# A change to a kernel

A Trainium2 kernel in Tile for eight cores. Each change is traced through the code before it is run; then its result is given, and at the end why.

## The inputs

From the reference program:

~~~python
D_MODEL = 2048
BATCH = 1
SEQ = 512
DEPTH = 1
SGU_WIDTH = D_MODEL // 2
SGU_CHUNK = 128
SGU_GROUPS = 8
SGU_GROUP_DIM = SGU_WIDTH // SGU_GROUPS
HY_WIDTH = D_MODEL // 2
HY_ORDER = 2
HY_SHORT = 3
HY_EMB = 33
HY_BANDS = (HY_EMB - 1) // 2
HY_FILTER_HIDDEN = 64
HY_DIRS = 2
HY_DECAY_TARGET = 1e-2
HY_FAST_DECAY = 0.3
HY_SLOW_DECAY = 1.5
HY_FILTER_INIT_SCALE = 0.05
N_BRANCHES = 2
D_FF = 4 * D_MODEL
IN_WIDTH = 2 * SGU_WIDTH + (HY_ORDER + 1) * HY_WIDTH + N_BRANCHES * D_MODEL
N_MOD = 6
DEEPNORM_ALPHA = (2.0 * DEPTH) ** 0.25
DEEPNORM_BETA = (8.0 * DEPTH) ** -0.25
LN_EPS = 1e-5
kernel_name = "hybrid_gmlp_hyena_deepnorm_adaln_block"
~~~

## The kernel

This version passes the check below. Parts that the changes do not touch are left out, as marked.

~~~python
import math
import ml_dtypes
import numpy as np
import concourse.bass as bass
import concourse.tile as tile
from concourse import mybir
BF = mybir.dt.bfloat16
F32 = mybir.dt.float32
ACT = mybir.ActivationFunctionType
ALU = mybir.AluOpType
AX = mybir.AxisListType
GROUPS = [list(range(8))]
AXES = ("core_a", "core_b", "hbm")
L = 512
ALPHA = 2.0 ** 0.25
EPS = 1e-5
# ... lines 17 to 38 left out
def _split3(a):
    a = a.astype(np.float32)
    hi = a.astype(ml_dtypes.bfloat16)
    r = a - hi.astype(np.float32)
    mid = r.astype(ml_dtypes.bfloat16)
    lo = (r - mid.astype(np.float32)).astype(ml_dtypes.bfloat16)
# ... lines 45 to 47 left out
def _constants():
# ... lines 49 to 51 left out
    half = 2 * np.pi / 1024 * np.outer(t + 0.5, k + 0.5)
    full = 2 * np.pi / 1024 * np.outer(t, k + 0.5)
    dft = np.stack([_tiles(np.cos(half)), _tiles(np.sin(half))], 1).astype(bf)
    kdft = np.stack([_tiles(np.cos(full)), _tiles(-np.sin(full))], 1).astype(bf)
    tl = np.linspace(0.0, 1.0, L, dtype=np.float32)[:, None]
    omega = (2.0 * math.pi * np.arange(L, dtype=np.float32)[:, None] / L).astype(np.float32)
    bands = np.linspace(1e-4, 15, 16, dtype=np.float32)[None, :]
    feats = np.concatenate([tl, np.cos(bands * omega), -np.sin(bands * omega)], -1).astype(np.float32)
    feats = np.stack([p.T for p in _split3(feats)], 1)
    lo, hi = math.log(1e-2) / 1.5, math.log(1e-2) / 0.3
    deltas = np.abs(np.linspace(lo, hi, 1024, dtype=np.float32))
    win = (np.exp(-tl * deltas) / 512.0).astype(bf)
    eye = np.eye(128, dtype=np.float32)
# ... lines 65 to 76 stand in the diff
        def acc(name):
            return pp.tile([128, 512], F32, name=name, tag="acc", bufs=3)
        def ch(name):
            return pp.tile([128, 512], F32, name=name, tag="ch", bufs=3)
        turn = [0]
        def any_acc(name):
            turn[0] += 1
            return (acc, ch)[turn[0] % 2](name)
        def sm(name, shape=(128, 512), dt=F32):
            return pp.tile(list(shape), dt, name=name, tag="sm", bufs=2)
        def block(outs_, n, name):
# ... lines 88 to 93 stand in the diff
                send(cc, 0, dst, src, cc.shared_outs[0], pat)
        crow = T([2, 128], BF, "crow")
        s.dma_start(out=crow[:], in_=I["c"][0, :].rearrange("(a b) -> a b", b=128))
        xt = T([128, 4, 256], BF, "xt", tag="z0")
        s.dma_start(out=xt[:], in_=I["x"][0].rearrange("(n p) d -> p n d", p=128))
        badar = T([96, 128], BF, "badar")
        s.dma_start(out=badar[:], in_=I["b_ada"][0, :].rearrange("(a b) -> a b", b=128))
        eye = T([128, 128], BF, "eye")
        dma(out=eye[:], in_=K["eye"][:, :])
        wada1 = T([128, 2, 4096], BF, "wada1", tag="RD")
# ... lines 104 to 119 stand in the diff
        win = wina[:, 0:16 * 640].rearrange("p (k g c) -> p k g c", k=16, c=128)
        wgt = wina[:, 16 * 640:16 * 1152].rearrange("p (g k c) -> p g k c", g=2, c=256)
        wiv = I["w_in"][0]
        w5 = wiv[:, 0:5120].rearrange("d (g c) -> d g c", c=1024)
        w4 = wiv[:, 5120:9216].rearrange("(k p) (g c) -> p g k c", p=128, c=2048)
        KS = [2 * r + j for j in range(2) for r in range(8)]
        def load_win(k):
            dma(out=win[:, k], in_=w5[k * 128:(k + 1) * 128, :, bass.ds(pid * 128, 128)])
        for k in KS[:5]:
            load_win(k)
        w3 = T([64, 4, 128], BF, "w3", tag="a1")
        dma(out=w3[:], in_=I["hy_w3"][0].rearrange("h (g c) -> h g c", c=1024)[:, :, bass.ds(pid * 128, 128)])
        wind = T([128, 4, 128], BF, "wind", tag="a2")
        dma(out=wind[:], in_=K["win"][:, :].rearrange("(n p) c -> p n c", p=128)[:, :, bass.ds(pid * 128, 128)])
        skr = T([1, 2, 128], BF, "skr")
        dma(out=skr[:], in_=I["hy_skip"][:, :, :])
        ct = T([128, 16384], BF, "ct")
        xall = ct[:, 0:8192].rearrange("p (r j f) -> p r j f", r=8, j=2)
        wo = ct[:, 8192:12288].rearrange("p (k c) -> p k c", c=256)
        gt = ct[:, 12288:14336].rearrange("p (n a c) -> p n a c", n=4, c=128)
# ... lines 140 to 142 left out
        dft = et[:, 4096:8192].rearrange("p (i n f) -> p i n f", i=2, n=4)
# ... lines 144 to 146 left out
        xto = T([128, 2, 512], BF, "xto")
        for j in range(2):
            p = sm(f"pxt{j}", (128, 512), BF)
            for n in range(4):
                pe.transpose(p[:, n * 128:(n + 1) * 128], xt[:, n, j * 128:(j + 1) * 128], eye[:])
            v.tensor_copy(xto[:, j, :], p[:])
        pc = sm("pc", (128, 2), BF)
        pe.transpose(pc[:, 0:2], crow[:], eye[0:2, 0:2])
# ... lines 155 to 164 stand in the diff
            v.tensor_copy(part[:], pm[:, 0:n])
            return part
# ... lines 167 to 177 stand in the diff
            send(cc, 0, mala[:], mpa[:], so[0], "R p f -> S p R f")
            for j in range(2):
                send(cc, 1 + j, xall[:, :, j, :], xto[:, j, :], xall[:, :, j, :], "R p f -> S p R f")
# ... lines 181 to 201 stand in the diff
        small.append(lambda: dma(out=lbrb[:], in_=I["sgu_ln_b"][:, :]))
        sbrb = T([1, 128], BF, "sbrb")
        small.append(lambda: dma(out=sbrb[:], in_=I["sgu_b"][0]))
        for k in KS[5:]:
            load_win(k)
            if small:
                small.pop(0)()
        dma(out=kdft, in_=K["kdft"][:, :, :, :])
        dma(out=dft, in_=K["dft"][:, :, :, :])
        for g in range(2):
            for q in range(2):
                dma(out=wgt[:, g, 8 * q:8 * q + 8, :], in_=w4[:, g, 8 * q:8 * q + 8, bass.ds(pid * 256, 256)])
                if small:
                    small.pop(0)()
        while small:
            small.pop(0)()
        lrow = T([32, 128], BF, "lrow")
        dma(out=lrow[0:16, :], in_=I["ln1_g"][0, :].rearrange("(a b) -> a b", b=128))
# ... lines 220 to 242 stand in the diff
            return y
# ... lines 244 to 383 stand in the diff
        vm2 = T([128, 4], F32, "vm2")
        v.tensor_tensor(vm2[:], vs[:, 0:4], vs[:, 0:4], ALU.mult)
        v.tensor_tensor(vm2[:], vs[:, 4:8], vm2[:], ALU.subtract)
        vr = T([128, 4], F32, "vr")
        v.tensor_scalar(vm2[:], vm2[:], EPS, None, ALU.add)
        s.activation(vm2[:], vm2[:], ACT.Sqrt)
        v.reciprocal(vr[:], vm2[:])
# ... lines 391 to 441 stand in the diff
                p = acc(f"pa{h}{j}")
# ... lines 443 to 449 stand in the diff
                for j in range(2):
                    mix = T([128, 256], BF, f"mix{h}{j}", tag=f"b{2 * h + j}")
                    p = ch(f"pbh{h}{j}")
                    for k in range(8):
                        pe.matmul(p[:, 0:256], wbb[:, k, j * 128:(j + 1) * 128], yall[1][:, k, hs], start=(k == 0), stop=(k == 7))
                    tb = T([128, 256], F32, f"tb{j}", tag=("a2", "a4")[j])
                    v.tensor_tensor(tb[:], p[:, 0:256], gates[1][j][:, hs], ALU.mult)
                    v.tensor_tensor(mix[:], tb[:], ta[:, j, hs], ALU.add)
# ... lines 458 to 488 stand in the diff
                st = T([1, 2, 512], BF, f"st{h}")
# ... lines 490 to 501 stand in the diff
        rstd = T([128, 512], F32, "rstd", tag="z1")
        std = T([128, 512], F32, "std", tag="z2")
        var = T([128, 512], F32, "var", tag="q0")
        gb = T([128, 8, 2], F32, "gb")
# ... lines 506 to 570 stand in the diff
            for n in range(4):
                p = any_acc(f"pm2{n}")
                fo = fall[n // 2][:, :, :, (n % 2) * 128:(n % 2) * 128 + 128]
# ... lines 574 to 579 stand in the diff
                v.scalar_tensor_tensor(r2[:], p[:, 0:256], rst2[:, n:n + 1], g2b[:], ALU.mult, ALU.mult)
                v.tensor_tensor(r2[:], r2[:], base[:, n, :], ALU.add)
                v.tensor_reduce(s2[:, 0:1], r2[:], AX.X, ALU.add)
                s.activation(r2s[:], r2[:], ACT.Square, accum_out=s2[:, 1:2])
                send(cc, n, sall[:, n], s2[:], sall[:, n], "R p f -> S p R f")
                m2 = T([128, 4], F32, f"m2_{n % 2}")
                v.tensor_reduce(m2[:, 0:2], sall[:, n].rearrange("p r f -> p f r"), AX.X, ALU.add)
                v.tensor_scalar(m2[:, 0:2], m2[:, 0:2], 1.0 / 2048.0, None, ALU.mult)
                v.tensor_tensor(m2[:, 2:3], m2[:, 0:1], m2[:, 0:1], ALU.mult)
                v.tensor_tensor(m2[:, 2:3], m2[:, 1:2], m2[:, 2:3], ALU.subtract)
                v.tensor_scalar(m2[:, 2:3], m2[:, 2:3], EPS, None, ALU.add)
                s.activation(m2[:, 2:3], m2[:, 2:3], ACT.Sqrt)
                v.reciprocal(m2[:, 3:4], m2[:, 2:3])
                v.scalar_tensor_tensor(r2[:], r2[:], m2[:, 0:1], l2r[:, 0, :], ALU.subtract, ALU.mult)
                yo = T([128, 256], BF, f"yo{n % 2}", tag=f"b{2 + n % 2}")
                v.scalar_tensor_tensor(yo[:], r2[:], m2[:, 3:4], l2r[:, 1, :], ALU.mult, ALU.add)
                send(cc, 4 + n, oall[:, n], yo[:], oall[:, n], "R p f -> S p R f")
                dma(out=out[0][n * 128:(n + 1) * 128, :], in_=oall[:, n].rearrange("p r c -> p (r c)"))
~~~

## The check

Each version is built for the chip and then run in the instruction-level simulator with its race detector on. The run must end, and the outputs must be finite and agree with the reference within bounds. A version can fail by a data race, a semaphore race, a deadlock, NaN or inf, wrong values, a read of memory that it has not written, or a refusal by the build. The simulator fills memory that was never written with NaN and refuses most reads of bytes that still belong to an earlier tile. Tile gives a tile its slot at its first write; tiles of one tag take their slots in the order in which the code first writes them, while other ready work may be reordered; a deadlock over slots is found when the kernel is built. The race detector takes semaphore waits and drains, with what follows from them, as order. Queue order serves between TensorE's matmuls and transposes, except in the row-tile case below; on another engine it does not order a compute instruction's write after an earlier compute instruction's read, whatever the distance. It also counts as data races, when nothing orders them, two engines on one PSUM bank and 32-partition quadrant, reads included; two matmuls from different row tiles of one tiling mode into one bank and quadrant; and two Pool instructions in which different Q7 cores both read or both write the same 16 partitions, the cores being counted from each operand's start partition. A wait on an engine's compute instruction covers its earlier compute instructions. Most reads of SBUF or PSUM bytes last written under another tensor's name are refused, padding included.

## Change 1, to the kernel above

~~~diff
--- before.py
+++ after.py
@@ -65,12 +65,23 @@
     return dict(dft=dft, kdft=kdft, feats=np.ascontiguousarray(feats), win=win, eye=eye.astype(bf))
 def kernel(tc, ins, outs):
     nc = tc.nc
-    v, s, pe = nc.vector, nc.scalar, nc.tensor
+    class Ordered:
+        def __init__(self, eng, names):
+            self.eng, self.names = eng, names
+        def __getattr__(self, n):
+            f = getattr(self.eng, n)
+            if n not in self.names:
+                return f
+            return lambda *a, **k: tc.keep_in_program_order(f(*a, **k))
+    v = Ordered(nc.vector, ("tensor_copy", "tensor_tensor", "tensor_scalar", "scalar_tensor_tensor", "tensor_reduce",
+                            "reciprocal", "memset"))
+    s = Ordered(nc.scalar, ("activation", "copy", "dma_start"))
+    pe = Ordered(nc.tensor, ("matmul", "transpose"))
     K = {n: nc.inline_tensor(a, name="const_" + n) for n, a in _constants().items()}
     I = {n: a for n, a in ins.items()}
     out = outs[0]
     pid = nc.sync.partition_id()
-    dma = nc.sync.dma_start
+    dma = Ordered(nc.sync, ("dma_start",)).dma_start
     with tc.sbuf_pool(name="sb", bufs=1) as sb, tc.psum_pool(name="ps", bufs=1) as pp:
         def T(shape, dt=F32, name=None, tag=None):
             return sb.tile(list(shape), dt, name=name, tag=tag or name)
@@ -88,6 +99,7 @@
             return tc.collective(replica_groups=GROUPS, shared_outs=outs_, sems=n, stream=name)
         def send(cc, i, dst, src, sync, pat):
             inc = cc.remote_dma_broadcast_einops(dst, src, remote_sem=cc.sems[i], repeat=pat)
+            tc.keep_in_program_order(cc.last_trigger)
             cc.wait_inc(cc.sems[i], inc, acquire=[sync])
         def xchg(dst, src, pat, name):
             with block([dst], 1, name) as cc:
@@ -104,16 +116,16 @@
         wav = I["w_ada"][0].rearrange("(j p) c -> p j c", p=128)
         for i in range(4):
             dma(out=wada1[:, :, i * 1024:(i + 1) * 1024], in_=wav[:, :, i * 1024:(i + 1) * 1024])
-        NB = 40
-        rows = T([NB, 128], BF, "rows")
+        rowsa = T([21, 128], BF, "rowsa")
+        rowsb = T([15, 128], BF, "rowsb")
+        rowsf = T([3, 64], BF, "rowsf")
         bv = I["b_in"][0, :]
         feats = T([33, 3, 512], BF, "feats", tag="SZ")
         dma(out=feats[:], in_=K["feats"][:, :, :])
         w1 = T([33, 64], BF, "w1")
         dma(out=w1[:], in_=I["hy_w1"][0])
-        v.memset(rows[:], 0.0)
-        for j, n in ((37, "hy_b1"), (38, "hy_b2"), (39, "hy_freq")):
-            dma(out=rows[j:j + 1, 0:64], in_=I[n][:, :])
+        for j, n in enumerate(("hy_b1", "hy_b2", "hy_freq")):
+            dma(out=rowsf[j:j + 1, :], in_=I[n][:, :])
         w2r = T([64, 64], BF, "w2r")
         dma(out=w2r[:], in_=I["hy_w2"][0])
         wina = T([128, 16 * 1152], BF, "wina", tag="RB")
@@ -155,10 +167,12 @@
         csil = T([128, 2], BF, "csil")
         s.activation(csil[:], pc[:, 0:2], ACT.Silu)
         mods = T([128, 96], F32, "mods")
-        def modpart(lo, hi, wsl, nm):
+        def modpart(lo, hi, wsl, nm, mid=(-1, None)):
             n = hi - lo
             pm = sm("pm" + nm)
             for q in range(n):
+                if q == mid[0]:
+                    mid[1]()
                 for j in range(2):
                     pe.matmul(pm[:, q:q + 1], wsl(j, q), csil[:, j:j + 1], start=(j == 0), stop=(j == 1))
             part = T([128, n], F32, "mpart" + nm)
@@ -167,11 +181,12 @@
         def modsum(al, lo, hi):
             v.tensor_reduce(mods[:, lo:hi], al.rearrange("p r f -> p f r"), AX.X, ALU.add)
             v.tensor_tensor(mods[:, lo:hi], mods[:, lo:hi], badc[:, lo:hi], ALU.add)
-        mpa = modpart(0, 32, lambda j, q: wada1[:, j, q * 128:(q + 1) * 128], "a")
         pb = sm("pb", (128, 96), BF)
-        pe.transpose(pb[:], badar[:], eye[0:96, 0:96])
         badc = T([128, 96], F32, "badc")
-        v.tensor_copy(badc[:], pb[:])
+        def bias():
+            pe.transpose(pb[:], badar[:], eye[0:96, 0:96])
+            v.tensor_copy(badc[:], pb[:])
+        mpa = modpart(0, 32, lambda j, q: wada1[:, j, q * 128:(q + 1) * 128], "a", (24, bias))
         mala = T([128, 8, 32], F32, "mala", tag="mal")
         with block([mala[:], xall], 3, "in") as cc:
             so = cc.shared_outs
@@ -181,21 +196,21 @@
         v.tensor_copy(win[0:1, 10:16:2, 0, 0:1], mpa[0:1, 0:3].unsqueeze(2))
         v.tensor_copy(win[0:1, 1:16:2, 0, 0:1], mpa[0:1, 0:8].unsqueeze(2))
         small = []
-        small.append(lambda: dma(out=rows[0:5, :], in_=bv[0:5120].rearrange("(g c) -> g c", c=1024)[:, bass.ds(pid * 128, 128)]))
+        small.append(lambda: dma(out=rowsa[0:5, :], in_=bv[0:5120].rearrange("(g c) -> g c", c=1024)[:, bass.ds(pid * 128, 128)]))
         for t in range(3):
-            small.append(lambda t=t: dma(out=rows[9 + 3 * t:12 + 3 * t, :],
+            small.append(lambda t=t: dma(out=rowsa[9 + 3 * t:12 + 3 * t, :],
                          in_=I["hy_conv_w"][0, t, :].rearrange("(g c) -> g c", c=1024)[:, bass.ds(pid * 128, 128)]))
-        small.append(lambda: dma(out=rows[18:21, :], in_=I["hy_conv_b"][0, :].rearrange("(g c) -> g c", c=1024)[:, bass.ds(pid * 128, 128)]))
+        small.append(lambda: dma(out=rowsa[18:21, :], in_=I["hy_conv_b"][0, :].rearrange("(g c) -> g c", c=1024)[:, bass.ds(pid * 128, 128)]))
         vbr = T([1, 128], BF, "vbr")
         small.append(lambda: dma(out=vbr[:], in_=bv[1024:2048][bass.ds(pid * 128, 128)].unsqueeze(0)))
         for g in range(2):
-            small.append(lambda g=g: dma(out=rows[5 + 2 * g:7 + 2 * g, :],
+            small.append(lambda g=g: dma(out=rowsa[5 + 2 * g:7 + 2 * g, :],
                          in_=bv[5120 + 2048 * g:7168 + 2048 * g][bass.ds(pid * 256, 256)].rearrange("(a b) -> a b", b=128)))
-        small.append(lambda: dma(out=rows[21:22, :], in_=I["sgu_ln_g"][:, :]))
-        small.append(lambda: dma(out=rows[22:24, :], in_=I["b_o"][0, :].rearrange("(a b) -> a b", b=128)))
+        small.append(lambda: dma(out=rowsb[0:1, :], in_=I["sgu_ln_g"][:, :]))
+        small.append(lambda: dma(out=rowsb[1:3, :], in_=I["b_o"][0, :].rearrange("(a b) -> a b", b=128)))
         for j, n in ((24, "ln1_g"), (26, "ln1_b")):
-            small.append(lambda j=j, n=n: dma(out=rows[j:j + 2, :], in_=I[n][0, bass.ds(pid * 256, 256)].rearrange("(a b) -> a b", b=128)))
-        small.append(lambda: dma(out=rows[28:36, :], in_=I["b_m1"][0, :].rearrange("(a b) -> a b", b=128)))
+            small.append(lambda j=j, n=n: dma(out=rowsb[j - 21:j - 19, :], in_=I[n][0, bass.ds(pid * 256, 256)].rearrange("(a b) -> a b", b=128)))
+        small.append(lambda: dma(out=rowsb[7:15, :], in_=I["b_m1"][0, :].rearrange("(a b) -> a b", b=128)))
         sgw = T([128, 128], BF, "sgw")
         small.append(lambda: dma(out=sgw[:], in_=I["sgu_w"][0, 0]))
         lbrb = T([1, 128], BF, "lbrb")
@@ -220,23 +235,25 @@
         dma(out=lrow[16:32, :], in_=I["ln1_b"][0, :].rearrange("(a b) -> a b", b=128))
         dma(out=wba, in_=I["w_branch_a"][0].rearrange("(k p) c -> p k c", p=128))
         dma(out=wbb, in_=I["w_branch_b"][0].rearrange("(k p) c -> p k c", p=128))
-        wada2 = T([128, 2, 8192], BF, "wada2", tag="RA")
-        for i in range(4):
-            dma(out=wada2[:, :, i * 2048:(i + 1) * 2048], in_=wav[:, :, 4096 + i * 2048:6144 + i * 2048])
-        dma(out=wo, in_=I["w_o"][0].rearrange("(k p) c -> p k c", p=128))
+        rt = T([128, 16384], BF, "rt")
+        wada2 = rt[:].rearrange("p (b j c) -> p b j c", b=4, j=2)
+        wm1 = rt[:].rearrange("p (b k c) -> p b k c", b=4, k=16)
         l2r = T([128, 3, 256], BF, "l2r")
-        for j, n in enumerate(("ln2_g", "ln2_b", "b_m2")):
-            dma(out=l2r[:, j, :], in_=I[n][:, :].to_broadcast([128, 256]))
-        pr0 = sm("pr0", (128, NB), BF)
-        pe.transpose(pr0[:, 0:8], rows[32:40, :], eye[32:40, 32:40])
-        col0 = T([128, 8], F32, "col0")
-        v.tensor_copy(col0[:], pr0[:, 0:8])
+        def load_late():
+            for i in range(4):
+                dma(out=wada2[:, i], in_=wav[:, :, 4096 + i * 2048:6144 + i * 2048])
+            for j, n in enumerate(("ln2_g", "ln2_b", "b_m2")):
+                dma(out=l2r[:, j, :], in_=I[n][:, :].to_broadcast([128, 256]))
+        pr0 = sm("pr0", (128, 4), BF)
+        pe.transpose(pr0[0:64, 0:3], rowsf[:], eye[0:3, 0:3])
+        col0 = T([64, 3], F32, "col0")
+        v.tensor_copy(col0[:], pr0[0:64, 0:3])
+        fb = T([64, 3], F32, "fb")
+        v.tensor_scalar(fb[:, 2:3], col0[:, 2:3], 1.0 / (2 * math.pi), None, ALU.mult)
+        v.tensor_scalar(fb[:, 0:2], col0[:, 0:2], fb[:, 2:3], None, ALU.mult)
         def sin_layer(p_in, b, nm):
-            y = T([64, 512], F32, "sy" + nm, tag="q" + str(int(nm) - 1))
-            fb = T([64, 2], F32, "sfb" + nm)
-            v.tensor_scalar(fb[:, 0:1], col0[0:64, 7:8], 1.0 / (2 * math.pi), None, ALU.mult)
-            v.tensor_tensor(fb[:, 1:2], fb[:, 0:1], col0[0:64, b:b + 1], ALU.mult)
-            v.tensor_scalar(y[:], p_in, fb[:, 0:1], fb[:, 1:2], ALU.mult, ALU.add)
+            y = T([64, 512], F32, "sy" + nm, tag=f"q{b}")
+            v.tensor_scalar(y[:], p_in, fb[:, 2:3], fb[:, b:b + 1], ALU.mult, ALU.add)
             n = T([64, 512], F32, "sn" + nm, tag="q2")
             v.tensor_scalar(n[:], y[:], MAGIC, MAGIC, ALU.add, ALU.subtract)
             v.tensor_tensor(y[:], y[:], n[:], ALU.subtract)
@@ -244,140 +261,181 @@
         p1 = sm("p1")
         for i in range(3):
             pe.matmul(p1[0:64, :], w1[:], feats[:, i, :], start=(i == 0), stop=(i == 2))
-        y1 = sin_layer(p1[0:64, :], 5, "1")
+        y1 = sin_layer(p1[0:64, :], 0, "1")
         h1 = T([64, 512], F32, "h1", tag="q4")
         s.activation(h1[:], y1[:], ACT.Sin, scale=6.283185)
         w2 = T([64, 64], F32, "w2")
         v.tensor_copy(w2[:], w2r[:])
-        p2 = sm("p2")
-        pe.matmul(p2[0:64, :], w2[:], h1[:], start=True, stop=True)
-        y2 = sin_layer(p2[0:64, :], 6, "2")
-        h2f = T([64, 512], BF, "h2f", tag="a4")
-        s.activation(h2f[:], y2[:], ACT.Sin, scale=6.283185)
-        w3p = T([64, 2, 2, 128], BF, "w3p", tag="a3")
-        v.tensor_tensor(w3p[:, 0], w3[:, 0:2], w3[:, 2:4], ALU.add)
-        v.tensor_tensor(w3p[:, 1], w3[:, 0:2], w3[:, 2:4], ALU.subtract)
         modsum(mala[:], 0, 32)
         sc1p = T([128, 16], F32, "sc1p")
         v.tensor_scalar(sc1p[:], mods[:, 16:32], 1.0, None, ALU.add)
         xf = xall.rearrange("p r j f -> p (r j) f")
-        for k in KS:
+        def modulate(i):
+            k = KS[i]
             v.tensor_scalar(xf[:, k, :], xf[:, k, :], sc1p[:, k:k + 1], mods[:, k:k + 1], ALU.mult, ALU.add)
-        for n in range(4):
-            p = sm(f"pg{n}")
-            pe.matmul(p[:], h2f[:, n * 128:(n + 1) * 128], w3p[:].rearrange("h a b c -> h (a b c)"), start=True, stop=True)
-            v.tensor_tensor(gt[:, n], p[:].rearrange("p (a c) -> p a c", c=128),
-                            wind[:, n, :].unsqueeze(1).to_broadcast([128, 4, 128]), ALU.mult)
-        v.scalar_tensor_tensor(gt[0:1, 0, 0:2, :], skr[:], 1.0 / 512.0, gt[0:1, 0, 0:2, :], ALU.mult, ALU.add)
         ones = T([128, 128], BF, "ones")
         v.memset(ones[:], 1.0)
+        onesf = T([1, 128], F32, "onesf")
+        v.memset(onesf[:], 1.0)
         pacc = {g: (ch if g > 1 else acc)(f"pin{g}") for g in range(5)}
-        for i, k in enumerate(KS):
+        def inproj(i):
+            k = KS[i]
             for g in (2, 3, 4, 0):
                 pe.matmul(pacc[g][:], win[:, k, g, :], xf[:, k, :], start=(i == 0), stop=(i == 15))
             for n in range(4):
                 pe.matmul(pacc[1][:, n * 128:(n + 1) * 128], xf[:, k, n * 128:(n + 1) * 128], win[:, k, 1, :],
                           start=(i == 0 and n == 0), stop=False, skip_group_check=True)
+        for i in range(3):
+            modulate(i)
+        p2 = sm("p2")
+        pe.matmul(p2[0:64, :], w2[:], h1[:], start=True, stop=True)
+        y2 = sin_layer(p2[0:64, :], 1, "2")
+        h2f = T([64, 512], BF, "h2f", tag="a4")
+        s.activation(h2f[:], y2[:], ACT.Sin, scale=6.283185)
+        for i in range(3, 8):
+            modulate(i)
+        w3p = T([64, 2, 2, 128], BF, "w3p", tag="a3")
+        for i in range(6):
+            inproj(i)
+        v.tensor_tensor(w3p[:, 0], w3[:, 0:2], w3[:, 2:4], ALU.add)
+        v.tensor_tensor(w3p[:, 1], w3[:, 0:2], w3[:, 2:4], ALU.subtract)
+        def filt(n):
+            p = sm(f"pg{n}")
+            pe.matmul(p[:], h2f[:, n * 128:(n + 1) * 128], w3p[:].rearrange("h a b c -> h (a b c)"), start=True, stop=True)
+            v.tensor_tensor(gt[:, n], p[:].rearrange("p (a c) -> p a c", c=128),
+                            wind[:, n, :].unsqueeze(1).to_broadcast([128, 4, 128]), ALU.mult)
+            if n == 0:
+                v.scalar_tensor_tensor(gt[0:1, 0, 0:2, :], skr[:], 1.0 / 512.0, gt[0:1, 0, 0:2, :], ALU.mult, ALU.add)
+        for i in range(6, 16):
+            if i >= 8:
+                modulate(i)
+            inproj(i)
+            if i in (8, 9, 10, 11):
+                filt(i - 8)
+            if i == 13:
+                cola = T([128, 21], F32, "cola")
+                pra = sm("pra", (128, 21), BF)
+                pe.transpose(pra[:], rowsa[:], eye[0:21, 0:21])
+                v.tensor_copy(cola[:], pra[:])
         for n in range(4):
             pe.matmul(pacc[1][:, n * 128:(n + 1) * 128], ones[0:1, :], vbr[:], start=False, stop=(n == 3), skip_group_check=True)
-        prow = sm("prow", (128, NB), BF)
-        pe.transpose(prow[:, 0:36], rows[0:36, :], eye[0:36, 0:36])
-        col = T([128, 36], F32, "col")
-        v.tensor_copy(col[:], prow[:, 0:36])
-        for kt in range(4):
+        zc = T([128, 3, 512], BF, "zc", tag="SZ")
+        zps = [T([128, 514], F32, f"zp{g}", tag=f"z{g}") for g in range(3)]
+        c0s = [T([128, 512], F32, f"cv{g}", tag=f"q{g}") for g in range(3)]
+        for g in range(3):
+            v.memset(zps[g][:, 0:1], 0.0)
+            v.memset(zps[g][:, 513:514], 0.0)
+        def conv_a(g):
+            s.activation(zps[g][:, 1:513], pacc[2 + g][:], ACT.Identity, bias=cola[:, 2 + g:3 + g])
+            s.activation(c0s[g][:], zps[g][:, 0:512], ACT.Identity, bias=cola[:, 18 + g:19 + g], scale=cola[:, 9 + g:10 + g])
+        def conv_v(g):
+            zp, c0 = zps[g], c0s[g]
+            v.scalar_tensor_tensor(c0[:], zp[:, 1:513], cola[:, 12 + g:13 + g], c0[:], ALU.mult, ALU.add)
+            v.scalar_tensor_tensor(zc[:, g, :], zp[:, 2:514], cola[:, 15 + g:16 + g], c0[:], ALU.mult, ALU.add)
+        def spectrum(kt):
             p = sm(f"psp{kt}")
             for ri in range(2):
                 for n in range(4):
                     pe.matmul(p[:, ri * 256:(ri + 1) * 256], kdft[:, ri, n, kt * 128:(kt + 1) * 128],
                               gt[:, n, 2 * ri:2 * ri + 2, :].rearrange("p a c -> p (a c)"), start=(n == 0), stop=(n == 3))
             s.copy(spec[:, kt].rearrange("p a b c -> p (a b c)"), p[:])
-        zc = T([128, 3, 512], BF, "zc", tag="SZ")
-        for g in range(3):
-            zp = T([128, 514], F32, f"zp{g}", tag=f"z{g}")
-            v.memset(zp[:, 0:1], 0.0)
-            v.memset(zp[:, 513:514], 0.0)
-            s.activation(zp[:, 1:513], pacc[2 + g][:], ACT.Identity, bias=col[:, 2 + g:3 + g])
-            c0 = T([128, 512], F32, f"cv{g}", tag=f"q{g}")
-            s.activation(c0[:], zp[:, 0:512], ACT.Identity, bias=col[:, 18 + g:19 + g], scale=col[:, 9 + g:10 + g])
-            v.scalar_tensor_tensor(c0[:], zp[:, 1:513], col[:, 12 + g:13 + g], c0[:], ALU.mult, ALU.add)
-            v.scalar_tensor_tensor(zc[:, g, :], zp[:, 2:514], col[:, 15 + g:16 + g], c0[:], ALU.mult, ALU.add)
         ut = T([128, 4, 128], BF, "ut0", tag="b0")
         x1t = T([128, 4, 128], BF, "x1t", tag="b1")
-        for src, dst in ((0, ut), (1, x1t)):
+        def tok_major(src, dst):
             p = sm(f"pzt{src}", (128, 512), BF)
             for n in range(4):
                 pe.transpose(p[:, n * 128:(n + 1) * 128], zc[:, src, n * 128:(n + 1) * 128], eye[:])
             v.tensor_copy(dst[:].rearrange("p n c -> p (n c)"), p[:])
+        conv_a(0)
+        conv_v(0)
+        conv_a(1)
+        spectrum(0)
+        spectrum(1)
+        tok_major(0, ut)
+        conv_v(1)
+        conv_a(2)
+        spectrum(2)
+        spectrum(3)
         uT = T([128, 512], BF, "uT", tag="a0")
         vg = T([128, 4, 128], F32, "vg", tag="q5")
         vst = T([128, 8], F32, "vst")
         vsq = T([128, 128], F32, "vsq")
         for n in range(4):
             s.activation(vg[:, n, :], pacc[1][:, n * 128:(n + 1) * 128], ACT.Gelu, accum_out=vst[:, n:n + 1])
-        s.activation(uT[:], pacc[0][:], ACT.Gelu, bias=col[:, 0:1])
+        s.activation(uT[:], pacc[0][:], ACT.Gelu, bias=cola[:, 0:1])
         for n in range(4):
             s.activation(vsq[:], vg[:, n, :], ACT.Square, accum_out=vst[:, 4 + n:5 + n])
         vsa = T([128, 8, 8], F32, "vsa")
         xchg(vsa[:], vst[:], "R p f -> S p R f", "vs")
-        yb = T([128, 512], BF, "yb", tag="b4")
-        for o in range(2):
+        yfs = [T([128, 4, 128], BF, f"yf{i}", tag=("b3", "a1")[i]) for i in range(2)]
+        def forward(o, u):
             pf = [ch(f"pf{o}{i}") for i in range(2)]
             for i in range(2):
                 for kt in range(4):
                     for n in range(4):
-                        pe.matmul(pf[i][:, kt * 128:(kt + 1) * 128], dft[:, i, n, kt * 128:(kt + 1) * 128], ut[:, n, :],
+                        pe.matmul(pf[i][:, kt * 128:(kt + 1) * 128], dft[:, i, n, kt * 128:(kt + 1) * 128], u[:, n, :],
                                   start=(n == 0), stop=(n == 3))
+            return pf
+        def product(o, pf):
             uc = pf[0][:].rearrange("p (k c) -> p k c", c=128)
             us = pf[1][:].rearrange("p (k c) -> p k c", c=128)
             kr = spec[:, :, 0, o, :]
             ki = spec[:, :, 1, o, :]
             tmp = [T([128, 4, 128], F32, f"ct{i}", tag=f"q{i}") for i in range(4)]
-            yf = [T([128, 4, 128], BF, f"yf{i}", tag=("b3", "a1")[i]) for i in range(2)]
             v.tensor_tensor(tmp[0][:], uc, kr, ALU.mult)
             v.tensor_tensor(tmp[3][:], uc, ki, ALU.mult)
             v.tensor_tensor(tmp[1][:], us, ki, ALU.mult)
-            v.tensor_tensor(yf[0][:], tmp[0][:], tmp[1][:], ALU.add)
+            v.tensor_tensor(yfs[0][:], tmp[0][:], tmp[1][:], ALU.add)
             v.tensor_tensor(tmp[2][:], us, kr, ALU.mult)
-            v.tensor_tensor(yf[1][:], tmp[2][:], tmp[3][:], ALU.subtract)
-            pi = ch(f"pi{o}")
-            if o == 0:
-                for n in range(4):
-                    for i in range(2):
-                        for kt in range(4):
-                            pe.matmul(pi[:, n * 128:(n + 1) * 128], dft[:, i, kt, n * 128:(n + 1) * 128], yf[i][:, kt, :],
-                                      start=(i == 0 and kt == 0), stop=(i == 1 and kt == 3))
-                ut = T([128, 4, 128], BF, "ut1", tag="b2")
-                v.tensor_tensor(ut[:].rearrange("p n c -> p (n c)"), pi[:], x1t[:].rearrange("p n c -> p (n c)"), ALU.mult)
-            else:
-                for i in range(2):
-                    for kt in range(4):
-                        pe.matmul(pi[:], yf[i][:, kt, :], dft[:, i, kt, :], start=(i == 0 and kt == 0), stop=(i == 1 and kt == 3))
-                v.tensor_tensor(yb[:], pi[:], zc[:, 2, :], ALU.mult)
+            v.tensor_tensor(yfs[1][:], tmp[2][:], tmp[3][:], ALU.subtract)
+        gates = [[T([128, 512], BF, f"gate{g}{j}") for j in range(2)] for g in range(2)]
+        pgt = {}
+        def gate(g, j, k0, k1):
+            if k0 == 0:
+                pgt[g, j] = acc(f"pgt{g}{j}")
+            p = pgt[g, j]
+            for k in range(k0, k1):
+                pe.matmul(p[:], wgt[:, g, k, j * 128:(j + 1) * 128], xf[:, k, :], start=(k == 0), stop=(k == 15))
+            if k1 == 16:
+                s.activation(gates[g][j][:], p[:], ACT.Sigmoid, bias=cola[:, 5 + 2 * g + j:6 + 2 * g + j])
+        pf = forward(0, ut)
+        conv_v(2)
+        tok_major(1, x1t)
+        product(0, pf)
+        v.tensor_copy(wada2[0:1, 0, 0, 0:1], vst[0:1, 0:1])
+        load_late()
+        gate(0, 0, 0, 16)
+        pi = ch("pi0")
+        for n in range(4):
+            for i in range(2):
+                for kt in range(4):
+                    pe.matmul(pi[:, n * 128:(n + 1) * 128], dft[:, i, kt, n * 128:(n + 1) * 128], yfs[i][:, kt, :],
+                              start=(i == 0 and kt == 0), stop=(i == 1 and kt == 3))
+        ut1 = T([128, 4, 128], BF, "ut1", tag="b2")
+        v.tensor_tensor(ut1[:].rearrange("p n c -> p (n c)"), pi[:], x1t[:].rearrange("p n c -> p (n c)"), ALU.mult)
+        prw = sm("prw", (128, 16), BF)
+        pe.transpose(prw[:, 0:15], rowsb[:], eye[0:15, 0:15])
+        colb = T([128, 15], F32, "colb")
+        v.tensor_copy(colb[:], prw[:, 0:15])
         pwt = sm("pwt", (128, 128), BF)
         pe.transpose(pwt[:], sgw[:], eye[:])
         wsT = T([128, 128], BF, "wsT")
         v.tensor_copy(wsT[:], pwt[:])
+        gate(0, 1, 0, 8)
+        pf = forward(1, ut1)
+        product(1, pf)
         prs = sm("prs")
         pe.matmul(prs[0:1, 0:128], ones[:, 0:1], wsT[:], start=True, stop=True)
         rsr = T([1, 128], F32, "rsr", tag="vsq")
         v.tensor_copy(rsr[:], prs[0:1, 0:128])
         lbr = T([1, 128], F32, "lbr")
         v.tensor_copy(lbr[:], lbrb[:])
-        onesf = T([1, 128], F32, "onesf")
-        v.memset(onesf[:], 1.0)
+        gate(0, 1, 8, 16)
         prb = sm("prb")
         pe.matmul(prb[:, 0:128], lbr[:], rsr[:], start=True, stop=False)
         pe.matmul(prb[:, 0:128], ones[0:1, :], sbrb[:], start=False, stop=True)
         rb = T([128, 128], F32, "rb")
         v.tensor_copy(rb[:], prb[:, 0:128])
-        gates = [[T([128, 512], BF, f"gate{g}{j}") for j in range(2)] for g in range(2)]
-        def gate(g, j):
-            p = acc(f"pgt{g}{j}")
-            for k in range(16):
-                pe.matmul(p[:], wgt[:, g, k, j * 128:(j + 1) * 128], xf[:, k, :], start=(k == 0), stop=(k == 15))
-            s.activation(gates[g][j][:], p[:], ACT.Sigmoid, bias=col[:, 5 + 2 * g + j:6 + 2 * g + j])
-        gate(0, 0)
-        gate(0, 1)
         vs = T([128, 8], F32, "vs")
         v.tensor_reduce(vs[:], vsa[:].rearrange("p r f -> p f r"), AX.X, ALU.add)
         v.tensor_scalar(vs[:], vs[:], 1.0 / 1024.0, None, ALU.mult)
@@ -391,51 +449,42 @@
         vn = T([128, 4, 128], BF, "vn", tag="a2")
         for n in range(4):
             v.tensor_scalar(vn[:, n, :], vg[:, n, :], vs[:, n:n + 1], vr[:, n:n + 1], ALU.subtract, ALU.mult)
+        gate(1, 0, 0, 8)
+        pi = ch("pi1")
+        for i in range(2):
+            for kt in range(4):
+                pe.matmul(pi[:], yfs[i][:, kt, :], dft[:, i, kt, :], start=(i == 0 and kt == 0), stop=(i == 1 and kt == 3))
         pmx = sm("pmx")
         for n in range(4):
             pe.matmul(pmx[:, n * 128:(n + 1) * 128], vn[:, n, :], wsT[:], start=True, stop=True)
         mx = T([128, 4, 128], F32, "mx", tag="q4")
-        v.scalar_tensor_tensor(mx[:], pmx[:].rearrange("p (n q) -> p n q", q=128), col[:, 21:22],
+        v.scalar_tensor_tensor(mx[:], pmx[:].rearrange("p (n q) -> p n q", q=128), colb[:, 0:1],
                                rb[:].unsqueeze(1).to_broadcast([128, 4, 128]), ALU.mult, ALU.add)
         ya = T([128, 512], BF, "ya", tag="a3")
         v.tensor_tensor(ya[:], mx[:].rearrange("p n q -> p (n q)"), uT[:], ALU.mult)
         xchg(yall[0], ya[:], "R p f -> S p R f", "ya")
-        gate(1, 0)
-        gate(1, 1)
+        yb = T([128, 512], BF, "yb", tag="b4")
+        v.tensor_tensor(yb[:], pi[:], zc[:, 2, :], ALU.mult)
         xchg(yall[1], yb[:], "R p f -> S p R f", "yb")
-        mpb = modpart(32, 80, lambda j, q: wada2[:, j, q * 128:(q + 1) * 128], "b")
+        v.tensor_copy(wo[0:1, 0, 0:1], yb[0:1, 0:1])
+        dma(out=wo, in_=I["w_o"][0].rearrange("(k p) c -> p k c", p=128))
+        gate(1, 0, 8, 16)
+        gate(1, 1, 0, 16)
+        mpb = modpart(32, 80, lambda j, q: wada2[:, q // 16, j, q % 16 * 128:(q % 16 + 1) * 128], "b")
         malb = T([128, 8, 48], F32, "malb", tag="mal")
         xchg(malb[:], mpb[:], "R p f -> S p R f", "mb")
-        modsum(malb[:], 32, 80)
-        pidv = nc.vector.partition_id()
-        own = T([128, 4, 2], F32, "own")
-        for i in range(3):
-            v.tensor_copy(own[:, i, :], mods[:, bass.ds(pidv * 2 + (32 + 16 * i), 2)])
-        plr = sm("plr", (128, 32), BF)
-        pe.transpose(plr[:], lrow[:], eye[0:32, 0:32])
-        lng = T([128, 32], F32, "lng")
-        v.tensor_copy(lng[:], plr[:])
-        gall = T([128, 16], F32, "gall")
-        v.scalar_tensor_tensor(gall[:], mods[:, 64:80], 1.0, lng[:, 0:16], ALU.add, ALU.mult)
-        ball = T([128, 16], F32, "ball")
-        v.scalar_tensor_tensor(ball[:], mods[:, 64:80], 1.0, lng[:, 16:32], ALU.add, ALU.mult)
-        v.tensor_tensor(ball[:], ball[:], mods[:, 48:64], ALU.add)
-        gown = T([128, 2], F32, "gown")
-        v.scalar_tensor_tensor(gown[:], own[:, 2, :], 1.0, col[:, 24:26], ALU.add, ALU.mult)
-        gbo = T([128, 2], F32, "gbo")
-        v.tensor_tensor(gbo[:], own[:, 0, :], col[:, 22:24], ALU.mult)
         mixall = ct[:, 0:8192].rearrange("p (h r j f) -> p h r j f", h=2, r=8, j=2)
         qall = T([128, 2, 8, 2, 258], BF, "qall", tag="RD")
         stall = T([8, 2, 2, 512], BF, "stall", tag="SZ")
         malg = T([128, 8, 16], F32, "malg")
         ta = T([128, 2, 512], F32, "ta", tag="RJ")
-        wm1 = T([128, 16, 1024], BF, "wm1", tag="RA")
         m1v = I["w_m1"][0].rearrange("(k p) c -> p k c", p=128)
         m2v = I["w_m2"][0].rearrange("(r f p) c -> p f r c", r=8, f=8)
         wm2 = et[:].rearrange("p (f r c) -> p f r c", f=8, r=8)
         def load_wm1(c):
             for q in range(2):
-                dma(out=wm1[:, 8 * q:8 * q + 8, c * 256:(c + 1) * 256], in_=m1v[:, 8 * q:8 * q + 8, c * 256:(c + 1) * 256])
+                dma(out=wm1[:, c, 8 * q:8 * q + 8, :], in_=m1v[:, 8 * q:8 * q + 8, c * 256:(c + 1) * 256])
+        load_wm1(0)
         def bra(h):
             hs = slice(h * 256, (h + 1) * 256)
             for j in range(2):
@@ -443,7 +492,17 @@
                 for k in range(8):
                     pe.matmul(p[:, 0:256], wba[:, k, j * 128:(j + 1) * 128], yall[0][:, k, hs], start=(k == 0), stop=(k == 7))
                 v.tensor_tensor(ta[:, j, hs], p[:, 0:256], gates[0][j][:, hs], ALU.mult)
+        plr = sm("plr", (128, 32), BF)
+        pe.transpose(plr[:], lrow[:], eye[0:32, 0:32])
+        lng = T([128, 32], F32, "lng")
+        v.tensor_copy(lng[:], plr[:])
         bra(0)
+        pidv = nc.vector.partition_id()
+        own = T([128, 4, 2], F32, "own")
+        gall = T([128, 16], F32, "gall")
+        ball = T([128, 16], F32, "ball")
+        gown = T([128, 2], F32, "gown")
+        gbo = T([128, 2], F32, "gbo")
         with block([mixall, qall[:], stall[:], malg[:]], 11, "mid") as cc:
             for h in range(2):
                 hs = slice(h * 256, (h + 1) * 256)
@@ -458,31 +517,42 @@
                     send(cc, 2 * h + j, mixall[:, h, :, j, :], mix[:], mixall[:, h, :, j, :], "R p f -> S p R f")
                 if h == 0:
                     bra(1)
-            mpg = modpart(80, 96, lambda j, q: wada2[:, j, (48 + q) * 128:(49 + q) * 128], "g")
+            mpg = modpart(80, 96, lambda j, q: wada2[:, 3, j, q * 128:(q + 1) * 128], "g")
             send(cc, 10, malg[:], mpg[:], malg[:], "R p f -> S p R f")
-            load_wm1(0)
+            modsum(malb[:], 32, 80)
+            for i in range(3):
+                v.tensor_copy(own[:, i, :], mods[:, bass.ds(pidv * 2 + (32 + 16 * i), 2)])
+            v.tensor_tensor(gbo[:], own[:, 0, :], colb[:, 1:3], ALU.mult)
+            v.scalar_tensor_tensor(gown[:], own[:, 2, :], 1.0, colb[:, 3:5], ALU.add, ALU.mult)
+            v.scalar_tensor_tensor(gall[:], mods[:, 64:80], 1.0, lng[:, 0:16], ALU.add, ALU.mult)
+            v.scalar_tensor_tensor(ball[:], mods[:, 64:80], 1.0, lng[:, 16:32], ALU.add, ALU.mult)
+            v.tensor_tensor(ball[:], ball[:], mods[:, 48:64], ALU.add)
+            qf = qall[:, 0].rearrange("p r j f -> p (r j) f")
+            v.tensor_copy(qf[:, :, 256], gall[:])
+            v.tensor_copy(qf[:, :, 257], ball[:])
             r1 = T([128, 2, 512], F32, "r1", tag="RJ")
             rbf = T([128, 2, 512], BF, "rbf", tag="q4")
             rsq = T([128, 2, 512], BF, "rsq", tag="q5")
-            for h in range(2):
+            def project(h, j):
+                hs = slice(h * 256, (h + 1) * 256)
+                q = T([128, 256], BF, f"qs{h}{j}", tag=("b4", "a3", "b2", "b3")[2 * h + j])
+                p = any_acc(f"po{h}{j}")
+                for i, k in enumerate(KS):
+                    pe.matmul(p[:, 0:256], wo[:, k, j * 128:(j + 1) * 128], mixall[:, h, k // 2, k % 2, :], start=(i == 0), stop=(i == 15))
+                t = T([128, 256], F32, f"tr{j}", tag=("a2", "a4")[j])
+                s.activation(t[:], p[:, 0:256], ACT.Identity, bias=gbo[:, j:j + 1], scale=own[:, 0, j:j + 1])
+                v.scalar_tensor_tensor(r1[:, j, hs], xto[:, j, hs], ALPHA, t[:], ALU.mult, ALU.add)
+                s.activation(q[:], r1[:, j, hs], ACT.Copy, scale=gown[:, j:j + 1])
+                v.tensor_copy(rbf[:, j, hs], r1[:, j, hs])
+                s.activation(rsq[:, j, hs], r1[:, j, hs], ACT.Square)
+                send(cc, 4 + 2 * h + j, qall[:, h, :, j, 0:256], q[:], qall[:, h, :, j, :], "R p f -> S p R f")
+                if (h, j) != (1, 1):
+                    c = 1 + 2 * h + j
+                    v.tensor_copy(wm1[0:1, c, 0:16:8, 0:1], q[0:1, 0:2].unsqueeze(2))
+                    load_wm1(c)
+            def sums(h):
                 hs = slice(h * 256, (h + 1) * 256)
                 pst = sm(f"pst{h}")
-                for j in range(2):
-                    q = T([128, 256], BF, f"qs{h}{j}", tag=("b4", "a3", "b2", "b3")[2 * h + j])
-                    p = any_acc(f"po{h}{j}")
-                    for i, k in enumerate(KS):
-                        pe.matmul(p[:, 0:256], wo[:, k, j * 128:(j + 1) * 128], mixall[:, h, k // 2, k % 2, :], start=(i == 0), stop=(i == 15))
-                    t = T([128, 256], F32, f"tr{j}", tag=("a2", "a4")[j])
-                    s.activation(t[:], p[:, 0:256], ACT.Identity, bias=gbo[:, j:j + 1], scale=own[:, 0, j:j + 1])
-                    v.scalar_tensor_tensor(r1[:, j, hs], xto[:, j, hs], ALPHA, t[:], ALU.mult, ALU.add)
-                    s.activation(q[:], r1[:, j, hs], ACT.Copy, scale=gown[:, j:j + 1])
-                    v.tensor_copy(rbf[:, j, hs], r1[:, j, hs])
-                    s.activation(rsq[:, j, hs], r1[:, j, hs], ACT.Square)
-                    send(cc, 4 + 2 * h + j, qall[:, h, :, j, 0:256], q[:], qall[:, h, :, j, :], "R p f -> S p R f")
-                    if (h, j) != (1, 1):
-                        c = 1 + 2 * h + j
-                        v.tensor_copy(wm1[0:1, 0:16:8, c * 256:c * 256 + 1], q[0:1, 0:2].unsqueeze(2))
-                        load_wm1(c)
                 for i, t in ((0, rbf), (1, rsq)):
                     for j in range(2):
                         pe.matmul(pst[0:1, i * 256:(i + 1) * 256], ones[:, 0:1], t[:, j, hs], start=(j == 0), stop=(j == 1))
@@ -490,12 +560,20 @@
                 v.tensor_copy(st[:, 0, :], pst[0:1, :])
                 v.tensor_tensor(st[:, 1, :], pst[0:1, :], st[:, 0, :], ALU.subtract)
                 send(cc, 8 + h, stall[:, h], st[:], stall[:, h], "R p a f -> S (R p) a f")
-                if h == 0:
-                    qf = qall[:, 0].rearrange("p r j f -> p (r j) f")
-                    v.tensor_copy(qf[:, :, 256], gall[:])
-                    v.tensor_copy(qf[:, :, 257], ball[:])
-        for f in range(8):
-            dma(out=wm2[:, f], in_=m2v[:, f])
+            project(0, 0)
+            project(0, 1)
+            project(1, 0)
+            sums(0)
+            project(1, 1)
+            def up(h, f):
+                n = 258 if h == 0 else 256
+                p = any_acc(f"pm1{h}{f}")
+                for i, k in enumerate(KS):
+                    pe.matmul(p[:, 0:n], wm1[:, f // 2, k, f % 2 * 128:f % 2 * 128 + 128], qall[:, h, k // 2, k % 2, 0:n],
+                              start=(i == 0), stop=(i == 15))
+                return p
+            pm = {(0, 0): up(0, 0)}
+            sums(1)
         modsum(malg[:], 80, 96)
         v.tensor_copy(own[:, 3, :], mods[:, bass.ds(pidv * 2 + 80, 2)])
         mub = T([128, 512], F32, "mub", tag="z0")
@@ -506,65 +584,76 @@
         rst2 = T([128, 4], F32, "rst2")
         fall0 = T([128, 8, 8, 256], BF, "fall0", tag="RB")
         fall = [fall0[:], ct[:].rearrange("p (f r c) -> p f r c", f=8, r=8)]
+        ftb = T([128, 4, 256], BF, "ftb", tag="q1")
+        def stats(h):
+            hs = slice(h * 256, (h + 1) * 256)
+            ps = sm(f"pstb{h}")
+            for i in range(2):
+                pe.matmul(ps[:], ones[0:8, :], stall[:, h, i, :], start=(i == 0), stop=(i == 1))
+            v.tensor_scalar(mub[:, hs], ps[:, 0:256], 1.0 / 2048.0, None, ALU.mult)
+            v.tensor_tensor(var[:, hs], mub[:, hs], mub[:, hs], ALU.mult)
+            v.scalar_tensor_tensor(var[:, hs], ps[:, 256:512], 1.0 / 2048.0, var[:, hs], ALU.mult, ALU.subtract)
+            v.tensor_scalar(var[:, hs], var[:, hs], EPS, None, ALU.add)
+            s.activation(std[:, hs], var[:, hs], ACT.Sqrt)
+        def tok_scale(h):
+            hs = slice(h * 256, (h + 1) * 256)
+            pr2 = sm(f"pr2{h}")
+            for n in range(2):
+                pe.matmul(pr2[:, n:n + 1], rstd[0:1, h * 256 + n * 128:h * 256 + (n + 1) * 128], onesf[0:1, 0:1], start=True, stop=True)
+            v.tensor_copy(rst2[:, 2 * h:2 * h + 2], pr2[:, 0:2])
+            v.tensor_tensor(rst2[:, 2 * h:2 * h + 2], rst2[:, 2 * h:2 * h + 2], rst2[:, 2 * h:2 * h + 2], ALU.mult)
+        dg = T([128, 2, 128], F32, "dg", tag="q3")
+        dgh = T([128, 2, 2, 128], BF, "dgh", tag="a0")
+        g2b = T([128, 256], F32, "g2b", tag="gate00")
+        gbm2 = T([128, 256], F32, "gbm2", tag="gate01")
+        x1 = T([128, 2, 512], BF, "x1", tag="q2")
+        lg = T([128, 2, 2], F32, "lg")
+        def g2_rows():
+            for j in range(2):
+                v.tensor_scalar(dg[:, j, :], eye[:], own[:, 3, j:j + 1], None, ALU.mult)
+            v.tensor_copy(dgh[:, 0], dg[:])
+            v.tensor_tensor(dgh[:, 1], dg[:], dgh[:, 0], ALU.subtract)
+            pg2 = sm("pg2")
+            for i in range(2):
+                pe.matmul(pg2[:, 0:256], ones[:], dgh[:, i].rearrange("p j c -> p (j c)"), start=(i == 0), stop=(i == 1))
+            v.tensor_copy(g2b[:], pg2[:, 0:256])
+            v.tensor_tensor(gbm2[:], g2b[:], l2r[:, 2, :], ALU.mult)
+            v.tensor_scalar(lg[:, 0, :], colb[:, 3:5], ALPHA, None, ALU.mult)
+            v.tensor_scalar(lg[:, 1, :], colb[:, 5:7], ALPHA, None, ALU.mult)
+        def residual(h, j):
+            hs = slice(h * 256, (h + 1) * 256)
+            v.tensor_tensor(r1[:, j, hs], r1[:, j, hs], mub[:, hs], ALU.subtract)
+            v.tensor_tensor(r1[:, j, hs], r1[:, j, hs], rstd[:, hs], ALU.mult)
+            v.tensor_scalar(x1[:, j, hs], r1[:, j, hs], lg[:, 0, j:j + 1], lg[:, 1, j:j + 1], ALU.mult, ALU.add)
         with block(fall, 16, "ffn") as cc:
             for h in range(2):
                 hs = slice(h * 256, (h + 1) * 256)
-                n = 258 if h == 0 else 256
                 for f in range(8):
-                    p = any_acc(f"pm1{h}{f}")
-                    for i, k in enumerate(KS):
-                        pe.matmul(p[:, 0:n], wm1[:, k, f * 128:(f + 1) * 128], qall[:, h, k // 2, k % 2, 0:n], start=(i == 0), stop=(i == 15))
+                    p = pm[h, f] if (h, f) in pm else up(h, f)
                     if f == 0:
-                        ps = sm(f"pstb{h}")
-                        for i in range(2):
-                            pe.matmul(ps[:], ones[0:8, :], stall[:, h, i, :], start=(i == 0), stop=(i == 1))
-                        v.tensor_scalar(mub[:, hs], ps[:, 0:256], 1.0 / 2048.0, None, ALU.mult)
-                        v.tensor_tensor(var[:, hs], mub[:, hs], mub[:, hs], ALU.mult)
-                        v.scalar_tensor_tensor(var[:, hs], ps[:, 256:512], 1.0 / 2048.0, var[:, hs], ALU.mult, ALU.subtract)
-                        v.tensor_scalar(var[:, hs], var[:, hs], EPS, None, ALU.add)
-                        s.activation(std[:, hs], var[:, hs], ACT.Sqrt)
+                        pm[h, 1] = up(h, 1)
+                        stats(h)
                     if h == 0:
                         v.tensor_scalar(gb[:, f, 0:1], p[:, 256:257], -1.0, None, ALU.mult)
-                        v.tensor_tensor(gb[:, f, 1:2], p[:, 257:258], col[:, 28 + f:29 + f], ALU.add)
+                        v.tensor_tensor(gb[:, f, 1:2], p[:, 257:258], colb[:, 7 + f:8 + f], ALU.add)
                     a = T([128, 256], F32, f"fa{f % 2}", tag=("a2", "a4")[f % 2])
                     v.scalar_tensor_tensor(a[:], mub[:, hs], gb[:, f, 0:1], p[:, 0:256], ALU.mult, ALU.add)
                     v.scalar_tensor_tensor(a[:], std[:, hs], gb[:, f, 1:2], a[:], ALU.mult, ALU.add)
-                    ft = T([128, 256], BF, f"ft{f % 4}", tag=("b4", "a3", "b0", "b1")[f % 4])
-                    v.scalar_tensor_tensor(ft[:], a[:], 0.0, a[:], ALU.max, ALU.mult)
-                    send(cc, 8 * h + f, fall[h][:, f], ft[:], fall[h][:, f], "R p f -> S p R f")
-                v.reciprocal(rstd[:, hs], std[:, hs])
-                pr2 = sm(f"pr2{h}")
-                for n in range(2):
-                    pe.matmul(pr2[:, n:n + 1], rstd[0:1, h * 256 + n * 128:h * 256 + (n + 1) * 128], onesf[0:1, 0:1], start=True, stop=True)
-                v.tensor_copy(rst2[:, 2 * h:2 * h + 2], pr2[:, 0:2])
-                v.tensor_tensor(rst2[:, 2 * h:2 * h + 2], rst2[:, 2 * h:2 * h + 2], rst2[:, 2 * h:2 * h + 2], ALU.mult)
-        dg = T([128, 2, 128], F32, "dg", tag="q3")
-        dgh = T([128, 2, 2, 128], BF, "dgh", tag="q1")
-        for j in range(2):
-            v.tensor_scalar(dg[:, j, :], eye[:], own[:, 3, j:j + 1], None, ALU.mult)
-        v.tensor_copy(dgh[:, 0], dg[:])
-        v.tensor_tensor(dgh[:, 1], dg[:], dgh[:, 0], ALU.subtract)
-        pg2 = sm("pg2")
-        for i in range(2):
-            pe.matmul(pg2[:, 0:256], ones[:], dgh[:, i].rearrange("p j c -> p (j c)"), start=(i == 0), stop=(i == 1))
-        g2b = T([128, 256], F32, "g2b", tag="gate00")
-        v.tensor_copy(g2b[:], pg2[:, 0:256])
-        gbm2 = T([128, 256], F32, "gbm2", tag="gate01")
-        v.tensor_tensor(gbm2[:], g2b[:], l2r[:, 2, :], ALU.mult)
-        lg = T([128, 2, 2], F32, "lg")
-        v.tensor_scalar(lg[:, 0, :], col[:, 24:26], ALPHA, None, ALU.mult)
-        v.tensor_scalar(lg[:, 1, :], col[:, 26:28], ALPHA, None, ALU.mult)
-        x1 = T([128, 2, 512], BF, "x1", tag="q2")
-        base = T([128, 4, 256], F32, "base", tag="RA")
-        for j in range(2):
-            v.tensor_tensor(r1[:, j, :], r1[:, j, :], mub[:], ALU.subtract)
-            v.tensor_tensor(r1[:, j, :], r1[:, j, :], rstd[:], ALU.mult)
-            v.tensor_scalar(x1[:, j, :], r1[:, j, :], lg[:, 0, j:j + 1], lg[:, 1, j:j + 1], ALU.mult, ALU.add)
-        for n in range(4):
-            p = sm(f"px1{n}", (128, 256), BF)
-            for j in range(2):
-                pe.transpose(p[:, j * 128:(j + 1) * 128], x1[:, j, n * 128:(n + 1) * 128], eye[:])
-            v.tensor_tensor(base[:, n, :], p[:], gbm2[:], ALU.add)
+                    ft = T([128, 256], BF, f"ft{f}", tag=("b4", "a3", "b0", "b1")[f])[:] if f < 4 else ftb[:, f - 4, :]
+                    v.scalar_tensor_tensor(ft, a[:], 0.0, a[:], ALU.max, ALU.mult)
+                    send(cc, 8 * h + f, fall[h][:, f], ft, fall[h][:, f], "R p f -> S p R f")
+                    if h == 0:
+                        v.tensor_copy(wm2[0:1, f, 0, 0:1], ft[0:1, 0:1])
+                        dma(out=wm2[:, f], in_=m2v[:, f])
+                    if f == 3:
+                        v.reciprocal(rstd[:, hs], std[:, hs])
+                    if f == 4:
+                        tok_scale(h)
+                        if h == 0:
+                            g2_rows()
+                    if f in (5, 6):
+                        residual(h, f - 5)
+        base = T([128, 4, 256], F32, "base", tag="RJ")
         oall = T([128, 4, 8, 256], BF, "oall", tag="RD")
         sall = T([128, 4, 8, 2], F32, "sall")
         with block([oall[:], sall[:]], 8, "out") as cc:
@@ -574,6 +663,11 @@
                 for f in range(8):
                     for r in range(8):
                         pe.matmul(p[:, 0:256], fo[:, f, r, :], wm2[:, f, r, :], start=(f == 0 and r == 0), stop=(f == 7 and r == 7))
+                    if n == 0 and f < 4:
+                        px = sm(f"px1{f}", (128, 256), BF)
+                        for j in range(2):
+                            pe.transpose(px[:, j * 128:(j + 1) * 128], x1[:, j, f * 128:(f + 1) * 128], eye[:])
+                        v.tensor_tensor(base[:, f, :], px[:], gbm2[:], ALU.add)
                 r2 = T([128, 256], F32, f"r2_{n % 2}", tag=("gate10", "a0")[n % 2])
                 s2 = T([128, 2], F32, f"s2_{n % 2}")
                 r2s = T([128, 256], F32, f"r2s{n % 2}", tag=("gate11", "a1")[n % 2])
~~~

### Trace

**Step 1. Hunks, in diff order.**
- Wrapper: `Ordered` passes most vector, scalar, tensor and sync-DMA calls to `tc.keep_in_program_order`; `send` does so for `cc.last_trigger`.
- `rows` [40,128] becomes `rowsa` [21,128], `rowsb` [15,128] and `rowsf` [3,64]; the memset goes.
- `modpart` takes `mid`; the `badar` transpose runs at q = 24.
- Small loads get new row indices.
- `wada2` and `wm1` become views of one tile `rt`; the `wada2`, `l2r` and `wo` loads move later.
- `pr0`/`fb`, the modulation, filter, in-projection, conv, spectrum, gates and `pi1`/`yb` are reordered. `col` becomes `cola` and `colb`.
- In "mid", `modsum(malb)`, `own` and the `qf` copies move ahead of `project`; `up(0,0)` runs before `sums(1)`.
- "ffn" absorbs `g2_rows`, `residual` and the `wm2` loads. Tags change: `dgh` to a0, `ftb` to q1, `base` to RJ.
- `px1` transposes move into the last loop.

**Step 2. Can fixed program order deadlock over slots?** That needs a tile whose first write stands in the code before the last access of the tile whose slot it needs. By tag:
- z0: `xt`, `zp0`, `mub`. The `pxt` transposes of `xt` precede the memsets.
- q0: `sy1`, `cv0`, `ct0` twice, `var`. q1: `sy2`, `cv1`, `ct1` twice, `ftb`. q2: `sn1`, `sn2`, `cv2`, `ct2` twice, `x1`. `conv_v(2)` stands before `product(0, pf)`, so `cv2` is dead when `ct2` is written.
- a0: `uT` (last read in `ya`), `dgh`, `r2_1`. a1: `w3`, `yfs[1]`, `r2s1`. a3: `w3p` (last read in `filt(3)`), `ya`, `qs01`, `ft1`.
- b0 to b4: `ut0`, `x1t`, `ut1`, `yf0` and `yb` are read before the mix or `qs` tile of the same tag is written.
- RJ: `ta`, `r1`, `base`. `residual(1,1)` reads `r1` at h = 1, f = 6; `base` is first written in the out loop.

Every handover runs forward, so SBUF slots give no cycle.

**Step 3. PSUM slots under the same order.**
- ch has three: `pin2`, `pin3`, `pin4`. `pf00` needs `conv_a(0)`, `pf01` `conv_a(1)`, `pi0` `conv_a(2)`; all precede. `pf10` and `pf11` follow `product(0)`. `pi1` needs `pi0` free, and the `ut1` multiply precedes it.
- acc has three: `pin0`, `pin1`, `pgt00`. `pgt01` needs one back, and the Gelu reads come earlier. `pgt10` stays open across `pi1` and `pmx`, which use ch and sm.
- sm has two. `pb` is created before `pma` but written at q = 24; the slot comes at first write, so `pma` and `pb` take the two, and `pc` was already read into `csil`.
- In ffn at f = 0, `up(h,1)` runs before p of `up(h,0)` is read. `any_acc` alternates, so the two are in ch and acc.

No cycle is left.

**Step 4. Does interleaving break an accumulation?** `bias()` runs before the j loop of q = 24, so no two-matmul column group is split, and `pb` is another tile. In `pacc[1]` the start is set only at i = 0, n = 0; the other columns overwrite cleared bits. The PSUM page of the Trainium skill says `first_mm` clears the whole bank on the quadrants written. `filt` and the `pra` transpose write sm tiles, and two live tiles do not share a bank. The partial sums survive.

**Step 5. Are the new row tiles written completely?** `rowsa` gets 0:5, 5:7, 7:9, three times three from 9 to 17, then 18:21: all 21. `rowsb` gets 0, 1:3, then j-21:j-19 = 3:5 and 5:7, then 7:15: all 15. `rowsf` gets three full rows. Readers agree: `colb[:, 0:1]` was 21, `1:3` was 22:24, `3:5` was 24:26, `5:7` was 26:28, and `7 + f` was 28 + f. For `fb`, column 2 is freq/2π and columns 0 and 1 are the biases times it, as `sin_layer` needs.

**Step 6. Odd transposes: 3, 15 and 21 columns.** The PSUM page says that an odd count of 2-byte outputs zeroes the half-word after the last element. `pr0` is 4 wide and `prw` 16, so that half-word is unused there. `pra` is 21 wide, so it falls just past the tile, within a slot that is padded to a bank. `v.tensor_copy(cola[:], pra[:])` reads only 21. No value suffers; a refusal of that spill is not supported by anything printed.

**Step 7. `rt` holds two views: can a load overwrite live weights?** Block b of `wada2` has 2·2048 columns, block c of `wm1` 16·256: both 4096. mpb, q = 0..47, reads blocks 0, 1 and 2 (q = 16 gives block 1, offset 0; q = 47 block 2, offset 15). mpg reads block 3. `load_wm1(0)` stands after mpb. `load_wm1(1..3)` stands in `project`, after mpg. All are accesses to one tile, so the write after read is tracked, and no other tensor's name is involved. Source columns `4096 + i * 2048` agree with (32+q)·128.

**Step 8. Seed copies before loads.** `wada2[0:1,0,0,0:1]` from `vst`, `wo[0:1,0,0:1]` from `yb`, and `wm2[0:1,f,0,0:1]` from `ft` are [1,1]. The `wm1` copy is [1,2,1] on both sides. Each DMA overwrites its seed under the same tensor, ordered as write after write. `wm2` covers `et`, whose printed uses, `dft`, end at `pi1`; the `wba` and `wbb` reads end in "mid".

**Step 9. `qf` copies ahead of the sends.** They write columns 256 and 257; peers write 0:256, so the bytes are disjoint. `up(0,0)` reads 0:258 after sends 4 and 5 are acquired and after the copies. Every core issues those sends before its own `up(0,0)`, which does not need send 9. No wait among cores closes a circle.

**Step 10. Modulation and filter coverage.** `modulate` covers 0..2, 3..7, 8..15; `inproj` covers 0..5, 6..15, each after its modulation. `filt` 0..3 runs at i = 8..11, before `spectrum(0)`. `cola` is written at i = 13, before `conv_a(0)`.

**Step 11. The ffn tail.** `rstd` is written at f = 3, `tok_scale` reads it at f = 4, and `residual` at f = 5 and 6. `lg`, `g2b` and `gbm2` come from `g2_rows` at h = 0, f = 4, and `own[:, 3]` before the block. `onesf` is set early. `ftb` is 4·256·2 = 2048 B, the size of q1; h = 1 rewrites a row only after the tracked read by h = 0's send. `px1` f = 0..3 fills `base` before `r2` of n = 0 reads it.

**Step 12. Space.** `RA` becomes `rt` at the same 32 KiB. The row and column tiles grow by a few hundred bytes. Left-out lines hide part of the total, so no sum is formed.

**Step 13. Forecast.** No fault follows from the printed lines. The riskiest new access is `up(0,0)` inside "mid" with the `wm1` blocks laid over `wada2`. It is closed by `load_wm1(0)` standing after the mpb `modpart` on one tile, and by sends 4 and 5 standing before `up(0, 0)`. Residual doubt lies in the builder's ordering call and in the spill past `pra`. The version should pass.

Verdict before the run: it passes the check (chance of passing: 78 in 100).

### Result

The version passed the check.

## Why change 1 passed

A near version deadlocked:

~~~text
concourse.bass_interp.DeadlockException: Deadlock detected!
Tile ct2_634 (needed by I-640, InstTensorTensor from kernel.py::75) is waiting for a slot of tag 'q2' of pool 'sb' (bufs=1); all of that tag's slots are held by cv2_502.
If the tiles on a line above must be live at the same time, raise bufs= for their tag or give some of them another tag.
Core 0, ins I-641, InstTensorTensor from kernel.py::75 deadlocked waiting for instruction I-640, InstTensorTensor from kernel.py::75 to complete in instruction I-641
Core 0, ins I-642, InstTensorScalarPtr from kernel.py::75 deadlocked waiting for instruction I-641, InstTensorTensor from kernel.py::75 to start in instruction I-642
[cut]
~~~

From that version to this one:

~~~diff
--- before.py
+++ after.py
@@ -400,7 +400,7 @@
                 s.activation(gates[g][j][:], p[:], ACT.Sigmoid, bias=cola[:, 5 + 2 * g + j:6 + 2 * g + j])
         pf = forward(0, ut)
+        conv_v(2)
         tok_major(1, x1t)
         product(0, pf)
-        conv_v(2)
         v.tensor_copy(wada2[0:1, 0, 0, 0:1], vst[0:1, 0:1])
         load_late()
~~~

The place that broke in the near version is tag `q2`. `conv_a(2)` writes `cv2` into it, `conv_v(2)` is its last reader, and `product(0, pf)` then writes `ct2` into the same single slot. `v` sends `tensor_tensor` and `scalar_tensor_tensor` through `tc.keep_in_program_order`, so the vector instructions keep the order of the code. The line `conv_v(2)`, standing before `tok_major(1, x1t)` and `product(0, pf)`, is therefore what frees the slot in time.

The near version differs only in that this line stood after `product(0, pf)`. Its message says that `ct2_634`, needed by I-640, waits for a slot of `q2` held by `cv2_502`. I-641 waits for I-640 to complete, and I-642 waits for I-641 to start. I-640 is the `tmp[2]` product, the first write of `ct2`; by the order of the code I-641 fits the subtraction into `yfs[1]`, and I-642 the first `scalar_tensor_tensor` of `conv_v(2)`, which the message does not name. The reader that would free `cv2` was queued behind the writer that needed its slot.

`cv0` and `cv1` were safe in both versions, since `conv_v(0)` and `conv_v(1)` come earlier.

The slot rule comes from the message and the check; the fixed order from the `Ordered` class.

The trace in hindsight. Step 2 decided it: "`conv_v(2)` stands before `product(0, pf)`, so `cv2` is dead when `ct2` is written" states the very order that the near version lacks.

Step 1 misstates one move: `modsum(malb[:], 32, 80)` and the first three columns of `own` already stood ahead of the projections, before the "mid" block, and move later, into it; only the `qf` copies move ahead of `project`. Nothing later in the trace rests on that.

Step 2 lists only some tags before concluding "SBUF slots give no cycle"; `q3`, `q4`, `q5`, `a2` and `a4` are not listed there. The pass settles that.

Step 13 names `up(0,0)` as the riskiest access, while the near run points to `q2`, already closed in step 2. The run also settles, for build and simulator, both doubts left there: the ordering call, and the half-word past the 21 columns of `pra`. What the chip does with that half-word was not run.

Steps 8 and 12 rest partly on left-out lines: where `wba` and `wbb` lie, and the space total.

To carry over. When a change pins an engine's instructions to program order and tiles share a tag with `bufs=1`, check for each tag that the last reader of the old tile stands in the code before the first write of the next one on that engine.
